# A change to a kernel

A Trainium2 kernel in raw Bass for eight cores. Each change is traced through the code before it is run; then its result is given, and at the end why.

## The inputs

From the reference program:

~~~python
D_MODEL = 1024
BATCH = 16
SEQ = 2048
DEPTH = 1
SB_HEADS = 8
SB_HEAD_DIM = 64
MLA_HEADS = 8
MLA_NOPE_DIM = 64
MLA_ROPE_DIM = 32
MLA_V_DIM = 64
Q_LORA_RANK = 384
KV_LORA_RANK = 256
D_FF = 2816
CONV_WIDTH = 3
BLOCK_Q = 128
ROPE_BASE = 10000.0
EPS = 1e-6
SB_WIDTH = SB_HEADS * SB_HEAD_DIM
MLA_WIDTH = MLA_HEADS * MLA_V_DIM
MIX_WIDTH = SB_WIDTH + MLA_WIDTH
IN_COLS = 3 * SB_WIDTH + Q_LORA_RANK + KV_LORA_RANK + MLA_ROPE_DIM
MLA_QK_DIM = MLA_NOPE_DIM + MLA_ROPE_DIM
def setup_inputs(seed: int = 0) -> dict:
    key = jax.random.key(seed)
    ks = jax.random.split(key, 20)
    f32 = jnp.float32
    def nrm(k, shape, fan_in):
        return jax.random.normal(k, shape, f32) * (fan_in ** -0.5)
    def gain(k, shape):
        return 1.0 + 0.02 * jax.random.normal(k, shape, f32)
    x = jax.random.normal(ks[0], (BATCH, SEQ, D_MODEL), f32)
    offset = jax.random.randint(ks[1], (BATCH, 1), 0, 1024, dtype=jnp.int32)
    positions = (jnp.arange(SEQ, dtype=jnp.int32)[None, :] + offset).astype(jnp.int32)
    return {
        "x": x,
        "positions": positions,
        "g_mix": gain(ks[2], (DEPTH, D_MODEL)),
        "w_in": nrm(ks[3], (DEPTH, D_MODEL, IN_COLS), D_MODEL),
        "g_cq": gain(ks[4], (DEPTH, Q_LORA_RANK)),
        "w_uq": nrm(ks[5], (DEPTH, Q_LORA_RANK, MLA_HEADS * MLA_QK_DIM), Q_LORA_RANK),
        "g_ckv": gain(ks[6], (DEPTH, KV_LORA_RANK)),
        "w_ukv": nrm(ks[7], (DEPTH, KV_LORA_RANK, MLA_HEADS * (MLA_NOPE_DIM + MLA_V_DIM)), KV_LORA_RANK),
        "g_sb_out": gain(ks[8], (DEPTH, SB_WIDTH)),
        "g_mla_out": gain(ks[9], (DEPTH, MLA_WIDTH)),
        "w_out": nrm(ks[10], (DEPTH, MIX_WIDTH, D_MODEL), MIX_WIDTH),
        "g_ffn": gain(ks[11], (DEPTH, D_MODEL)),
        "w_up": nrm(ks[12], (DEPTH, D_MODEL, 2 * D_FF), D_MODEL),
        "conv_w": nrm(ks[13], (DEPTH, CONV_WIDTH, 2 * D_FF), CONV_WIDTH),
        "conv_b": 0.01 * jax.random.normal(ks[14], (DEPTH, 2 * D_FF), f32),
        "w_down": nrm(ks[15], (DEPTH, D_FF, D_MODEL), D_FF),
        "g_final": gain(ks[16], (D_MODEL,)),
    }
~~~

## The kernel

This version passes the check below. Parts that the changes do not touch are left out, as marked.

~~~python
import contextlib
import math
import numpy as np
import ml_dtypes
import concourse.bass as bass
import concourse.mybir as mybir
from concourse.bass_utils import run_bass_kernel_spmd
F32 = mybir.dt.float32
BF16 = mybir.dt.bfloat16
I32 = mybir.dt.int32
U8 = mybir.dt.uint8
AF = mybir.ActivationFunctionType
ALU = mybir.AluOpType
D = 1024
NCORES = 8
EPS = 1e-6
DFF = 2816
NJ = DFF // 128
# ... lines 19 to 26 left out
class Arena:
    def __init__(self, ap, limit):
        self.ap, self.off, self.limit = ap, 0, limit
    def take(self, shape, dt):
        esz = {F32: 4, BF16: 2, I32: 4}[dt]
        free = 1
# ... lines 33 to 47 left out
        self.at = {}
    def use(self, key, bank, takers=1):
        self.filled[bank] += 1
        before = self.taken[bank]
        self.taken[bank] += takers
        self.at[key] = (bank, before, self.filled[bank], self.taken[bank])
class Tally:
    def __init__(self):
        self.n, self.at = 0, {}
    def add(self, key):
        self.n += 1
        self.at[key] = self.n
def build_program(S, NSEQ):
    NB = S // 128
    NT = S // 512
    NU = NSEQ * NT
# ... lines 64 to 66 left out
        return nc.dram_tensor(name, list(shape), dt, kind="ExternalInput").ap()
# ... lines 68 to 100 left out
    SBP = [sb_pieces(T) for T in range(NT)]
# ... lines 102 to 106 left out
    def y_mp(u):
        st = [] if 0 <= u < NU else [("none", -1, 0)] * 25
# ... lines 109 to 116 left out
    def y_up(u):
        st = [("hc", u, 0)] if u % NT else []
        for j in range(NJ + 1):
            if j < NJ:
                st.append(("ug", u, j))
            if j:
                st.append(("cv", u, j - 1))
            if j < NJ:
                st += [("uv", u, j), ("cg", u, j)]
            if j:
                st.append(("gt", u, j - 1))
        return st
    def y_dense(u):
        n, p, d = u + 1, u - 1, u - 2
# ... lines 131 to 149 stand in the diff
        def placed(items, cost):
            total = sum(cost) or 1
            at, out = 0, []
# ... lines 153 to 157 left out
        py = placed(ys, [COST.get(it[0], 1) for it in ys])
        return [it for _, it in sorted(px + py, key=lambda p: p[0])]
# ... lines 160 to 166 left out
    def x_ml(u):
        p = MLP[u % NT]
# ... lines 169 to 172 left out
        return out
    ORDER = y_dense(-1)
    for u in range(NU):
# ... lines 176 to 183 stand in the diff
    slab_no, slab_end, slab_src = {}, [], []
    sb_no, sb_list = {}, []
    a_no, a_list = {}, []
    kv_no, kv_end = {}, []
    ny = 0
    def ybank(key, takers=1):
        nonlocal ny
        bk.use(key, 5 + ny % 3, takers)
        ny += 1
    def slab(item, group, row, end):
        slab_no.setdefault(item, []).append(len(slab_end))
        slab_end.append(end)
        slab_src.append((group, row))
# ... lines 197 to 202 stand in the diff
            if s0 is not None:
                pair, hh, kb, ql = ps[s0]
                sb_no[(u, s0)] = len(sb_list)
                sb_list.append((u, s0))
                bk.use((u, "z", s0), s0 % 4)
                if hh == 0 and kb == 4 * T + 3:
                    lkz_c.add((u, pair, 0))
                    lkz_c.add((u, pair, 1))
                    kv_no[(u, "s", pair)] = len(kv_end)
                    kv_end.append((u, "o", pair))
            if s3 is not None and ps[s3][2] > 0:
                lks_c.add((u, s3))
        elif kind == "sb":
            ps = SBP[T]
            _, s1, s2, s3, s4 = lags(i, len(ps), 5)
# ... lines 218 to 242 left out
        elif kind in TRN:
            if kind == "norm":
                xseq.add((u, i))
# ... lines 246 to 249 left out
            xn_c.add((kind, u, i))
        elif kind in ("tr", "ctr", "otr", "htr"):
            ybank((u, kind, i))
        elif kind == "c":
# ... lines 254 to 261 stand in the diff
            ybank((u, "qk", i), 2 if i < 4 else 1)
        elif kind == "v":
            if i == 0:
                slab(it, "in", 4, (u, "v", 3))
                slab(it, "in", 5, (u, "v", 3))
            ybank((u, "v", i))
# ... lines 268 to 282 left out
        elif kind in ("ug", "uv"):
# ... lines 284 to 286 left out
        elif kind in ("cg", "cv"):
# ... lines 288 to 297 left out
    at = bk.at
# ... lines 299 to 305 left out
    with contextlib.ExitStack() as es:
        def sbt(name, shape, dt):
            return es.enter_context(nc.sbuf_tensor(name, list(shape), dt))
        def sem(name):
            return es.enter_context(nc.semaphore(name))
# ... lines 311 to 315 left out
        stat = arena.take([128, 96], F32)
        so = [arena.take([128, 8], F32) for _ in range(4)]
# ... lines 318 to 320 left out
        kr_tm = arena.take([128, 4, 32], F32)
# ... lines 322 to 336 left out
        o_sb = [arena.take([128, 4, 512], BF16) for _ in range(2)]
        o_ml = arena.take([128, 4, 512], BF16)
# ... lines 339 to 350 left out
        xt = [xt_flat[:, i * D:(i + 1) * D] for i in range(2)]
        oT = xt_flat.bitcast(BF16).rearrange("p (a b) -> p a b", a=8)
        x1 = arena.take([128, 4, D], F32)
# ... lines 354 to 367 left out
        junk = th[1].bitcast(BF16)
# ... lines 369 to 379 left out
        full = [sem("full%d" % i) for i in range(8)]
        free = [sem("free%d" % i) for i in range(8)]
        k_cbf, k_invf, k_cw, k_gmix, k_gcb, k_gob, k_gffn, k_gfin = (
            sem(n) for n in ("k_cbf", "k_invf", "k_cw", "k_gmix", "k_gcb", "k_gob", "k_gffn", "k_gfin"))
        k_qz, k_vone = sem("k_qz"), sem("k_vone")
        l_c = [sem("l_c%d" % i) for i in range(WSLOTS)]
        st_w = [sem("st_w%d" % i) for i in range(WSLOTS)]
        l_pos = sem("l_pos")
        l_w = [sem("l_w%d" % i) for i in range(WSLOTS)]
        l_k = [sem("l_k%d" % i) for i in range(2)]
        l_v = [sem("l_v%d" % i) for i in range(2)]
        l_xt = [sem("l_xt%d" % i) for i in range(2)]
        l_x1 = [sem("l_x1_%d" % i) for i in range(4)]
# ... lines 393 to 404 stand in the diff
        n_av = 0
        for u, what, p in a_list:
            T = u % NT
            if what == "s":
                pair, hh, kb, ql = SBP[T][p]
                end = (u, "o", pair) if kb == 0 and hh == 1 else None
            else:
                h, kb, ql = MLP[T][p]
                end = (u, "mo", h) if kb == 0 else None
# ... lines 414 to 418 left out
        def is_full(eng, key):
            i, _, n, _ = at[key]
            eng.wait_ge(full[i], n)
            return banks[i]
        def is_taken(eng, key):
            i, _, _, n = at[key]
            eng.wait_ge(free[i], n)
        def freed(key):
            return free[at[key][0]]
        def wait_sp(eng, u, p):
            eng.wait_ge(d_sp, sp_c.at[(u, p)])
# ... lines 430 to 456 left out
        def wait_conv(eng, u, j, half):
            b, T = divmod(u, NT)
            if T:
                eng.wait_ge((d_cg, d_cv)[half], (b * (NT - 1) + T - 1) * NJ + j + 1)
            else:
                is_taken(eng, (u, ("ug", "uv")[half], j))
        class Own:
            def __init__(self, eng, sem_):
                self.eng, self.sem, self.n = eng, sem_, 0
            def settle(self, ins):
                ins.then_inc(self.sem)
                self.n += 1
                self.eng.wait_ge(self.sem, self.n)
        def tensor_program(pe):
            pe.wait_ge(k_cbf, 16)
            def fill(key):
                i, n, _, _ = at[key]
                if n:
                    pe.wait_ge(free[i], n)
# ... lines 476 to 481 left out
            for it in ORDER:
# ... lines 483 to 485 left out
                if kind == "sa":
                    ps = SBP[T]
                    s0 = lags(i, len(ps), 1)[0]
                    if s0 is not None:
                        pair, hh, kb, ql = ps[s0]
# ... lines 491 to 502 left out
                elif kind == "sb":
                    ps = SBP[T]
                    _, _, s2, _, s4 = lags(i, len(ps), 5)
                    if s2 is not None:
                        pair, hh, kb, ql = ps[s2]
# ... lines 508 to 513 left out
                        if two:
                            pe.wait_ge(d_lks, lks_c.at[(u, s2 - 2)])
                            ins = pe.matmul(p[:, 0:n], lhsT=nones, rhs=LKS[(pair % 2) * 2 + hh][:, ql:512], start=False, stop=True, skip_group_check=True)
                        ins.then_inc(full[at[(u, "c", s2)][0]])
                    if s4 is not None:
                        pair, hh, kb, ql = ps[s4]
# ... lines 520 to 568 left out
                elif kind in ("tr", "otr", "htr"):
                    key = (u, kind, i)
                    src = {"tr": "norm", "otr": "on", "htr": "hn"}[kind]
                    ptr = fill(key)[:].bitcast(BF16)
                    pe.wait_ge(d_xn, xn_c.at[(src, u, i)])
# ... lines 574 to 577 left out
                elif kind == "c":
# ... lines 579 to 581 left out
                    pa, pb_ = fill((u, "ca", i)), fill((u, "cb", i))
# ... lines 583 to 586 left out
                    ins.then_inc(full[at[(u, "ca", i)][0]])
                    for kc in range(8):
                        ins = pe.matmul(pb_[:, 0:256], lhsT=hT[:, kc, i * 128:(i + 1) * 128], rhs=w1[:, kc, 80:336], start=(kc == 0), stop=(kc == 7))
                    ins.then_inc(full[at[(u, "cb", i)][0]])
# ... lines 591 to 628 left out
                elif kind == "mC":
# ... lines 630 to 633 left out
                    pe.wait_ge(d_kcp, kcp_c.at[(u, i)])
# ... lines 635 to 661 left out
                elif kind == "dn":
# ... lines 663 to 665 left out
                    if i == 0:
                        pe.wait_ge(d_gt, gt_c.at[(u, NJ - 1)])
                    p = fill((u, "dn", i))
                    for j in range(NJ):
                        ins = pe.matmul(p[:, 0:256], lhsT=gT[:, j, blk * 128:(blk + 1) * 128], rhs=wd[j // 11][:, j % 11, :], start=(j == 0), stop=(j == NJ - 1))
# ... lines 671 to 676 stand in the diff
                    ins = act.activation(out=dst, in_=src, func=AF.Copy)
                else:
                    ins = act.activation(out=dst, in_=src, func=AF.Copy, scale=scale)
                ins.then_inc(freed(key))
# ... lines 681 to 689 stand in the diff
                b, T = divmod(u, NT)
                if kind == "sa":
                    ps = SBP[T]
                    s1 = lags(i, len(ps), 2)[1]
                    if s1 is not None:
# ... lines 695 to 699 left out
                        act.activation(out=e_sb[g % 2][:, 0:n], in_=p[:, 0:n], func=AF.Exp).then_inc(freed((u, "z", s1)))
                elif kind == "sb":
                    ps = SBP[T]
                    _, s1, _, s3, _ = lags(i, len(ps), 5)
                    if s3 is not None:
# ... lines 705 to 708 left out
                        act.activation(out=a_sb[k % 4][:, 0:n], in_=p[:, 0:n], func=AF.Exp).then_inc(freed((u, "c", s3)))
                    if s1 is not None:
# ... lines 711 to 713 left out
                        if g >= 3:
                            u3, p3 = sb_list[g - 3]
                            is_full(act, (u3, "c", p3))
                            if (u3, p3) in lks_c.at:
                                act.wait_ge(d_lks, lks_c.at[(u3, p3)])
                        act.activation(out=sp_sb[g % 3][:, 0:n], in_=e_sb[g % 2][:, 0:n], func=AF.Ln, bias=1.0).then_inc(d_sp)
                elif kind == "ma":
                    ps = MLP[T]
                    s1 = lags(i, len(ps), 2)[1]
                    if s1 is not None:
# ... lines 724 to 727 left out
                        act.activation(out=a_sb[k % 4][:, 0:n], in_=p[:, 0:n], func=AF.Exp, scale=MLA_SCALE).then_inc(freed((u, "mz", s1)))
                elif kind == "tab":
                    for bb in range(NSEQ):
# ... lines 731 to 760 stand in the diff
                    p = banks[at[key][0]]
# ... lines 762 to 771 stand in the diff
                    blk, g = divmod(i, 2)
                    m = u * 8 + i
                    s = i % 2
# ... lines 775 to 777 left out
                    act.activation(out=qr, in_=qv[:, :, 64:96], func=AF.Copy).then_inc(d_qr)
                    if i >= 2:
                        is_full(act, (u, "mtr", i - 2))
# ... lines 781 to 787 stand in the diff
                    act.wait_ge(st_v, 16 * (u + 1))
                    act.wait_ge(st_k, 16 * (u + 1))
# ... lines 790 to 796 stand in the diff
                        for pair in range(4):
                            is_taken(act, (u, "o", pair))
# ... lines 799 to 816 stand in the diff
                    key = (u, "ug" if half == 0 else "uv", i)
                    cj = i * 2 + half
                    dst = (cg if half == 0 else cv)[i % 2]
                    p = is_full(act, key)
                    if u * NJ + i >= 2:
                        act.wait_ge(d_gt, u * NJ + i - 1)
                    act.activation(out=dst, in_=p[:], func=AF.Identity, scale=cw[:, cj, 2:3], bias=cw[:, cj, 3:4]).then_inc(d_lin)
                    if T < NT - 1:
                        if i == 0 and half == 0 and T:
                            act.wait_ge(d_hc, b * (NT - 1) + T)
                        act.activation(out=halo[:, cj, :], in_=p[:, 510:512], func=AF.Copy).then_inc(d_hal)
                elif kind == "gt":
# ... lines 829 to 843 stand in the diff
                is_full(dve, key)
                if scale is None:
                    ins = dve.tensor_copy(dst, src)
                else:
                    ins = dve.tensor_scalar(out=dst, in0=src, scalar1=scale, scalar2=None, op0=ALU.mult)
                ins.then_inc(freed(key))
            def evac_tr(key, dst, parts):
                p = banks[at[key][0]][:].bitcast(BF16)[:, 0:parts * 128]
# ... lines 852 to 857 stand in the diff
                return xn[xn_slot[k]]
            dve.wait_ge(k_gmix, 16)
            for it in ORDER:
                kind, u, i = it[0], it[1], it[2]
                b, T = divmod(u, NT)
                if kind == "sa":
                    ps = SBP[T]
                    s3 = lags(i, len(ps), 4)[3]
                    if s3 is not None:
                        pair, hh, kb, ql = ps[s3]
                        if kb > 0:
# ... lines 869 to 872 left out
                            if kb == 4 * T + 3:
                                dve.wait_ge(d_lkz, lkz_c.at[(u, pair, hh)])
                            else:
                                dve.wait_ge(d_lks, lks_c.at[(u, s3 - 2)])
                            mul(lk[:, ql:512], lk[:, ql:512], sp_sb[g % 3][:, 0:512 - ql], ALU.add).then_inc(d_lks)
                elif kind == "sb":
                    ps = SBP[T]
                    s4 = lags(i, len(ps), 5)[4]
                    if s4 is not None and ps[s4][1] == 1 and ps[s4][2] == 0:
                        pair = ps[s4][0]
                        if u >= 2 and pair == 0:
                            dve.wait_ge(d_xn, xn_c.at[("on", u - 2, 3)])
                        evac((u, "o", pair), o_sb[u % 2][:, :, pair * 128:(pair + 1) * 128], banks[4][:].rearrange("p (a b) -> p a b", a=4))
                elif kind == "mb":
                    ps = MLP[T]
                    s2 = lags(i, len(ps), 3)[2]
                    if s2 is not None and ps[s2][1] == 0:
# ... lines 890 to 892 left out
                        if u >= 1 and h == 0:
                            dve.wait_ge(d_xn, xn_c.at[("on", u - 1, 3)])
                        rs = rec[h % 4]
                        own.settle(dve.reciprocal(rs, ov[:, :, 64]))
                        mul(o_ml[:, :, h * 64:(h + 1) * 64], ov[:, :, 0:64], rs.unsqueeze(2).to_broadcast([128, 4, 64])).then_inc(freed(key))
                elif kind == "tab":
                    dve.wait_ge(k_invf, 16)
                    for bb in range(NSEQ):
                        dve.wait_ge(l_pos, 16 * (bb + 1))
                        own.settle(dve.tensor_copy(posf, posi))
                        own.settle(mul(ang, invf.unsqueeze(1).to_broadcast([128, NB, 16]), posf.unsqueeze(2).to_broadcast([128, NB, 16])))
                        for which, shift in ((0, 0.0), (1, 0.25)):
                            own.settle(dve.tensor_scalar(out=rt0, in0=ang, scalar1=1.0 / TWO_PI, scalar2=shift, op0=ALU.mult, op1=ALU.add))
                            own.settle(dve.tensor_copy(ki, rt0))
                            own.settle(dve.tensor_copy(rt0, ki))
                            if bb or which:
                                dve.wait_ge(d_trig, 2 * bb + which)
                            own.settle(dve.scalar_tensor_tensor(out=rt1, in0=rt0, scalar=-CW1, in1=ang, op0=ALU.mult, op1=ALU.add))
                            own.settle(dve.scalar_tensor_tensor(out=rt1, in0=rt0, scalar=-CW2, in1=rt1, op0=ALU.mult, op1=ALU.add))
# ... lines 912 to 931 stand in the diff
                        key = (u, nm, i)
                        p = is_full(dve, key)
# ... lines 934 to 945 stand in the diff
                    x1v, x2v = kr_tm[:, :, 0:16], kr_tm[:, :, 16:32]
                    mul(rq[0], x1v, cs)
                    own.settle(mul(rq[1], x2v, sn))
                    mul(kro[:, :, 0:16], rq[0], rq[1], ALU.subtract)
                    mul(rq[2], x2v, cs)
                    own.settle(mul(rq[3], x1v, sn))
                    mul(kro[:, :, 16:32], rq[2], rq[3], ALU.add).then_inc(d_kro)
                elif kind == "qk":
                    key = (u, "qk", i)
                    p = banks[at[key][0]]
# ... lines 956 to 966 stand in the diff
                    blk, g = divmod(i, 2)
                    m = u * 8 + i
# ... lines 969 to 975 left out
                    own.settle(mul(rq[1], qr[:, :, 16:32], sinb))
                    mul(qtm[s][:, :, 64:80], rq[0], rq[1], ALU.subtract)
                    mul(rq[2], qr[:, :, 16:32], cosb)
                    own.settle(mul(rq[3], qr[:, :, 0:16], sinb))
                    mul(qtm[s][:, :, 80:96], rq[2], rq[3], ALU.add).then_inc(d_qtm)
# ... lines 981 to 983 left out
                        if u:
                            dve.wait_ge(st_vm, 16 * u)
# ... lines 986 to 992 stand in the diff
                    dve.wait_ge(st_v, 16 * (u + 1))
                    dve.wait_ge(st_k, 16 * (u + 1))
# ... lines 995 to 1011 stand in the diff
                    key = (u, "op", i)
                    if half == 0:
                        dve.wait_ge(l_x1[blk], 16 * (u + 1))
# ... lines 1015 to 1029 stand in the diff
                    own.settle(mul(hc[:, :, 0], halo[:, :, 1], cw[:, :, 1]))
                    own.settle(mul(hc[:, :, 1], halo[:, :, 0], cw[:, :, 0]))
                    own.settle(mul(hc[:, :, 0], hc[:, :, 0], hc[:, :, 1], ALU.add))
                    mul(hc[:, :, 1], halo[:, :, 1], cw[:, :, 0]).then_inc(d_hc)
                    dve.wait_ge(d_hc, b * (NT - 1) + T)
                elif kind in ("cg", "cv"):
# ... lines 1036 to 1038 left out
                    dst = (cg if half == 0 else cv)[i % 2]
# ... lines 1040 to 1042 left out
                    dve.wait_ge(d_lin, lin_c.at[(u, i, half)])
                    if T < NT - 1:
                        dve.wait_ge(d_hal, hal_c.at[(u, i, half)])
                    own.settle(dve.scalar_tensor_tensor(out=dst[:, 1:512], in0=p[:, 0:511], scalar=w1, in1=dst[:, 1:512], op0=ALU.mult, op1=ALU.add))
                    ins = dve.scalar_tensor_tensor(out=dst[:, 2:512], in0=p[:, 0:510], scalar=w0, in1=dst[:, 2:512], op0=ALU.mult, op1=ALU.add)
                    ins.then_inc(freed(key))
                    if T:
                        is_taken(dve, key)
                        mul(dst[:, 0:2], dst[:, 0:2], hc[:, cj, :], ALU.add).then_inc(done)
                elif kind == "gt":
                    dve.wait_ge(d_th, u * NJ + i + 1)
                    s = i % 2
                    dve.scalar_tensor_tensor(out=cg[s], in0=th[s], scalar=1.0, in1=cg[s], op0=ALU.add, op1=ALU.mult).then_inc(d_sg)
                elif kind == "dn":
                    q, blk = divmod(i, 4)
                    key = (u, "dn", i)
                    p = is_full(dve, key)
                    xs = x1[:, blk, q * 256:(q + 1) * 256]
                    dve.scalar_tensor_tensor(out=xs, in0=p[:, 0:256], scalar=0.5, in1=xs, op0=ALU.mult, op1=ALU.add).then_inc(freed(key))
                elif kind == "en":
                    n = u * 4 + i
# ... lines 1064 to 1070 stand in the diff
            nw = 0
            def weights():
                nonlocal nw
# ... lines 1074 to 1083 left out
            for it in ORDER:
                kind, u, i = it[0], it[1], it[2]
                b, T = divmod(u, NT)
                if kind == "sa":
                    ps = SBP[T]
                    s0 = lags(i, len(ps), 1)[0]
                    if s0 is not None and ps[s0][1] == 0 and ps[s0][2] == 4 * T + 3:
                        pair = ps[s0][0]
                        gp = u * 4 + pair
                        if gp >= 2:
# ... lines 1094 to 1097 left out
                            pool.wait_ge(d_lks, lks_c.at[(u2, (pair2 + 1) * n2 - 3)])
                        for hh in range(2):
                            pool.memset(LKS[(pair % 2) * 2 + hh], 0.0).then_inc(d_lkz)
                elif kind == "mB":
                    blk, g = divmod(i, 2)
                    if i == 0:
                        pool.wait_ge(d_kro, u + 1)
# ... lines 1105 to 1107 left out
                elif kind == "gt":
                    n = u * NJ + i
                    pool.wait_ge(d_sg, n + 1)
                    wait_conv(pool, u, i, 1)
                    pool.tensor_tensor(out=gT[:, i, :], in0=cg[i % 2], in1=cv[i % 2], op=ALU.mult).then_inc(d_gt)
                done.update(ends_of(it))
                weights()
        def sync_program(sp):
# ... lines 1116 to 1160 left out
            for it in ORDER:
# ... lines 1162 to 1164 left out
                if kind == "xload":
                    n = u * 4 + i
                    tb = T * 4 + i
                    if n >= 2:
                        sp.wait_ge(d_xn, xn_c.at[("norm", (n - 2) // 4, (n - 2) % 4)])
                    if i < 2 and u >= 3:
                        is_full(sp, (u - 3, "op", 7))
                    sp.dma_start(out=xt[n % 2], in_=x_d[b, tb * 128:(tb + 1) * 128, :]).then_inc(l_xt[n % 2], 16)
# ... lines 1173 to 1215 left out
                elif kind == "xl":
# ... lines 1217 to 1219 left out
                    sp.dma_start(out=x1[:, i, :], in_=x_d[b, tb * 128:(tb + 1) * 128, :]).then_inc(l_x1[i], 16)
                elif kind == "en":
                    tb = T * 4 + i
                    sp.wait_ge(d_y, u * 4 + i + 1)
                    sp.dma_start(out=out_d[b, tb * 128:(tb + 1) * 128, :], in_=x1[:, i, :]).then_inc(st_y[i], 16)
                done.update(ends_of(it))
                weights()
            for i in range(4):
                sp.wait_ge(st_y[i], 16 * NU)
# ... lines 1229 to 1286 left out
def kernel(**inputs):
    x = np.asarray(inputs["x"], np.float32)
    pos = np.asarray(inputs["positions"], np.int32)
    B, S, _ = x.shape
# ... lines 1291 to 1308 left out
~~~

## The check

Each version is built for the chip and then run in the instruction-level simulator with its race detector on. The run must end, and the outputs must be finite and agree with the reference within bounds. A version can fail by a data race, a semaphore race, a deadlock, NaN or inf, wrong values, a read of memory that it has not written, or a refusal by the build. The simulator fills memory that was never written with NaN and refuses most reads of bytes that still belong to an earlier tile.

## Change 1, to the kernel above

~~~diff
--- before.py
+++ after.py
@@ -131,19 +131,19 @@
         mp = y_mp(u)
         st = [("xload", n, 0), ("xload", n, 1)] + mp[:3] + [("dn", d, 0)] + mp[3:9] + [("dn", d, 1)] + mp[9:15]
         st += [("dn", d, 2)] + mp[15:] + [("dn", d, 3)]
-        st += [("dn", d, 4), ("norm", n, 0), ("xload", n, 2), ("dn", d, 5), ("tr", n, 0),
-               ("norm", n, 1), ("xload", n, 3), ("dn", d, 6), ("tr", n, 1), ("dn", d, 7),
+        st += [("qn", n, 0), ("dn", d, 4), ("qn", n, 1), ("norm", n, 0), ("xload", n, 2), ("dn", d, 5), ("tr", n, 0),
+               ("norm", n, 1), ("xload", n, 3), ("dn", d, 6), ("qn", n, 2), ("tr", n, 1), ("dn", d, 7), ("qn", n, 3),
                ("norm", n, 2), ("dn", d, 8), ("tr", n, 2), ("dn", d, 9), ("norm", n, 3), ("tab", n, 0), ("dn", d, 10),
-               ("tr", n, 3), ("dn", d, 11), ("dn", d, 12), ("dn", d, 13), ("c", n, 0), ("dn", d, 14),
-               ("en", d, 0), ("c", n, 1), ("ctr", n, 0), ("dn", d, 15), ("en", d, 1),
-               ("c", n, 2), ("ctr", n, 1), ("en", d, 2), ("c", n, 3), ("ctr", n, 2), ("en", d, 3)]
+               ("tr", n, 3), ("dn", d, 11), ("dn", d, 12), ("dn", d, 13), ("qe", d, 0), ("c", n, 0), ("dn", d, 14),
+               ("en", d, 0), ("qe", d, 1), ("c", n, 1), ("ctr", n, 0), ("dn", d, 15), ("en", d, 1), ("qe", d, 2),
+               ("c", n, 2), ("ctr", n, 1), ("en", d, 2), ("qe", d, 3), ("c", n, 3), ("ctr", n, 2), ("en", d, 3)]
         st += [("xl", p, i) for i in range(4)]
-        st += [("qk", n, 4), ("ctr", n, 3), ("on", p, 0), ("qk", n, 5), ("otr", p, 0),
-               ("krope", n, 0), ("on", p, 1), ("qk", n, 6), ("otr", p, 1), ("qk", n, 7), ("kstore", n, 0),
-               ("on", p, 2), ("op", p, 0), ("otr", p, 2), ("qk", n, 0), ("on", p, 3), ("op", p, 1),
+        st += [("qo", p, 0), ("qk", n, 4), ("ctr", n, 3), ("on", p, 0), ("qo", p, 1), ("qk", n, 5), ("otr", p, 0),
+               ("krope", n, 0), ("on", p, 1), ("qo", p, 2), ("qk", n, 6), ("otr", p, 1), ("qk", n, 7), ("kstore", n, 0),
+               ("on", p, 2), ("qo", p, 3), ("op", p, 0), ("otr", p, 2), ("qk", n, 0), ("on", p, 3), ("op", p, 1),
                ("otr", p, 3), ("qk", n, 1), ("op", p, 2), ("op", p, 3), ("op", p, 4), ("qk", n, 2), ("op", p, 5),
-               ("qk", n, 3), ("op", p, 6), ("hn", p, 0), ("op", p, 7), ("htr", p, 0),
-               ("hn", p, 1), ("v", n, 0), ("htr", p, 1), ("hn", p, 2), ("v", n, 1),
+               ("qh", p, 0), ("qk", n, 3), ("op", p, 6), ("hn", p, 0), ("qh", p, 1), ("op", p, 7), ("htr", p, 0),
+               ("hn", p, 1), ("qh", p, 2), ("v", n, 0), ("htr", p, 1), ("hn", p, 2), ("qh", p, 3), ("v", n, 1),
                ("htr", p, 2), ("hn", p, 3), ("v", n, 2), ("htr", p, 3), ("v", n, 3), ("vstore", n, 0)]
         return [it for it in st if 0 <= it[1] < NU and (it[0] != "tab" or it[1] == 0)]
     def woven(xs, ys):
@@ -176,8 +176,12 @@
         ORDER += woven(x_sb(u), y_dense(u))
         ORDER += woven(x_ml(u), y_up(u - 1) if u >= 1 else [])
     ORDER += y_dense(NU) + y_up(NU - 1) + y_dense(NU + 1)
+    def on_scalar(kind, u, i):
+        turn = {"mC": u, "qo": u + 1, "otr": u + 1, "qh": u + 1, "htr": u + 1}.get(kind, u - 1)
+        light = turn < 0 or turn >= NU or turn % NT < 2
+        return kind in ("c", "qe") or light and (kind in ("qn", "qo", "qh") or i % 2 == 0)
     bk = Banks()
-    xseq, sp_c, lks_c, lkz_c, kcp_c, xn_c, gt_c, lin_c, hal_c = (Tally() for _ in range(9))
+    xseq, sp_c, lks_c, lkz_c, kcp_c, xn_c, gt_c, lin_c, hal_c, ms_c, msv_c, rs_c = (Tally() for _ in range(12))
     xn_slot, xn_before = {}, {}
     xn_ring = []
     TRN = {"norm": "tr", "on": "otr", "hn": "htr"}
@@ -197,6 +201,9 @@
     for it in ORDER:
         kind, u, i = it[0], it[1], it[2]
         b, T = divmod(u, NT)
+        if kind in ("qn", "c", "qo", "qh", "qe"):
+            (ms_c if on_scalar(*it[:3]) else msv_c).add(it[:3])
+            rs_c.add(it[:3])
         if kind == "sa":
             ps = SBP[T]
             s0, _, _, s3 = lags(i, len(ps), 4)
@@ -254,8 +261,8 @@
             if i == 0:
                 slab(it, "c", 0, (u, "ca", 3))
                 slab(it, "c", 1, (u, "cb", 3))
-            ybank((u, "ca", i), 2)
-            ybank((u, "cb", i), 2)
+            ybank((u, "ca", i))
+            ybank((u, "cb", i))
         elif kind == "qk":
             if i % 2 == 0:
                 slab(it, "in", i // 2, (u, "qk", i + 1))
@@ -393,12 +400,11 @@
         st_k, st_v, st_km, st_vm = sem("st_k"), sem("st_v"), sem("st_km"), sem("st_vm")
         st_y = [sem("st_y%d" % i) for i in range(4)]
         s_act, s_dve = sem("s_act"), sem("s_dve")
-        d_rms, d_xn, d_crms, d_kro = (
-            sem(n) for n in ("d_rms", "d_xn", "d_crms", "d_kro"))
+        d_ms, d_msv, d_rs, d_krc, d_xn, d_kro = (sem(n) for n in ("d_ms", "d_msv", "d_rs", "d_krc", "d_xn", "d_kro"))
         d_trv, d_trig = sem("d_trv"), sem("d_trig")
         d_sp, d_lkz, d_lks, d_av = (sem(n) for n in ("d_sp", "d_lkz", "d_lks", "d_av"))
         d_qr, d_qtm, d_mcopy, d_kcp = (sem(n) for n in ("d_qr", "d_qtm", "d_mcopy", "d_kcp"))
-        d_oms, d_hms, d_yms, d_y = (sem(n) for n in ("d_oms", "d_hms", "d_yms", "d_y"))
+        d_y = sem("d_y")
         d_lin, d_cg, d_cv, d_th, d_sg, d_gt, d_hc, d_hal = (
             sem(n) for n in ("d_lin", "d_cg", "d_cv", "d_th", "d_sg", "d_gt", "d_hc", "d_hal"))
         a_end = []
@@ -671,6 +677,20 @@
                     ins.then_inc(full[at[(u, "dn", i)][0]])
         def scalar_program(act):
             own = Own(act, s_act)
+            squares = 0
+            def square(**k):
+                nonlocal squares
+                if squares:
+                    act.wait_ge(d_ms, squares)
+                squares += 1
+                return act.activation(func=AF.Square, **k)
+            def rstd(k, t, w):
+                if on_scalar(*k):
+                    act.wait_ge(d_ms, ms_c.at[k])
+                else:
+                    act.wait_ge(d_msv, msv_c.at[k])
+                own.settle(act.activation(out=t[:, w:2 * w], in_=t[:, 0:w], func=AF.Ln, bias=EPS))
+                act.activation(out=t[:, 2 * w:3 * w], in_=t[:, w:2 * w], func=AF.Exp, scale=-0.5).then_inc(d_rs)
             def evac(key, dst, src, scale=None):
                 is_full(act, key)
                 if scale is None:
@@ -681,9 +701,6 @@
             def evac_tr(key, dst, parts):
                 p = banks[at[key][0]][:].bitcast(BF16)[:, 0:parts * 128]
                 evac(key, dst, p.rearrange("p (a b) -> p a b", a=parts))
-            def rstd(dst, mid, src):
-                own.settle(act.activation(out=mid, in_=src, func=AF.Ln, bias=EPS))
-                return act.activation(out=dst, in_=mid, func=AF.Exp, scale=-0.5)
             act.wait_ge(k_cw, 16)
             for it in ORDER:
                 kind, u, i = it[0], it[1], it[2]
@@ -731,30 +748,34 @@
                         for which, dst in ((0, sin_t[bb]), (1, cos_t[bb])):
                             act.wait_ge(d_trv, 2 * bb + which + 1)
                             act.activation(out=dst, in_=rt1, func=AF.Sin).then_inc(d_trig)
-                elif kind == "norm":
+                elif kind == "qn" and on_scalar(kind, u, i):
                     n = xseq.at[(u, i)] - 1
                     c = (n % 8) * 4
-                    if u >= 3 and i == 0:
+                    if u >= 3:
                         act.wait_ge(d_sg, (u - 2) * NJ)
                     act.wait_ge(l_xt[n % 2], 16 * (n // 2 + 1))
-                    own.settle(act.activation(out=junk, in_=xt[n % 2], func=AF.Square, scale=D ** -0.5, accum_out=stat[:, c:c + 1]))
-                    rstd(stat[:, c + 2:c + 3], stat[:, c + 1:c + 2], stat[:, c:c + 1]).then_inc(d_rms)
-                elif kind == "tr" and i % 2 == 0:
+                    square(out=junk, in_=xt[n % 2], scale=D ** -0.5, accum_out=stat[:, c:c + 1]).then_inc(d_ms)
+                elif kind == "norm":
+                    c = ((xseq.at[(u, i)] - 1) % 8) * 4
+                    rstd(("qn", u, i), stat[:, c:c + 4], 1)
+                elif kind in ("hn", "en"):
+                    c = (32 if kind == "hn" else 64) + ((u * 4 + i) % 4) * 4
+                    rstd(("qh" if kind == "hn" else "qe", u, i), stat[:, c:c + 4], 1)
+                elif kind == "on":
+                    rstd(("qo", u, i), so[i], 2)
+                elif kind == "tr" and on_scalar(kind, u, i):
                     evac_tr((u, "tr", i), hT[:, :, i * 128:(i + 1) * 128], 8)
                 elif kind == "c":
                     scs = sc[i % 2]
                     pa = is_full(act, (u, "ca", i))
-                    act.activation(out=junk[:, 0:384], in_=pa[:, 0:384], func=AF.Square, scale=384 ** -0.5, accum_out=scs[:, 0:1])
                     if u:
                         act.wait_ge(d_kro, u)
-                    act.activation(out=kr_tm[:, i, :], in_=pa[:, 384:416], func=AF.Copy).then_inc(freed((u, "ca", i)))
+                    act.activation(out=kr_tm[:, i, :], in_=pa[:, 384:416], func=AF.Copy).then_inc(d_krc)
+                    square(out=junk[:, 0:384], in_=pa[:, 0:384], scale=384 ** -0.5, accum_out=scs[:, 0:1])
                     pb_ = is_full(act, (u, "cb", i))
-                    ins = act.activation(out=junk[:, 512:768], in_=pb_[:, 0:256], func=AF.Square, scale=256 ** -0.5, accum_out=scs[:, 1:2])
-                    ins.then_inc(freed((u, "cb", i)))
-                    is_cb = at[(u, "cb", i)]
-                    act.wait_ge(free[is_cb[0]], is_cb[3] - 1)
-                    rstd(scs[:, 4:6], scs[:, 2:4], scs[:, 0:2]).then_inc(d_crms)
-                elif kind == "ctr" and i % 2 == 0:
+                    act.activation(out=junk[:, 512:768], in_=pb_[:, 0:256], func=AF.Square, scale=256 ** -0.5, accum_out=scs[:, 1:2]).then_inc(d_ms)
+                    rstd(("c", u, i), scs, 2)
+                elif kind == "ctr" and on_scalar(kind, u, i):
                     evac_tr((u, "ctr", i), cT[:, :, i * 128:(i + 1) * 128], 5)
                 elif kind == "qk":
                     key = (u, "qk", i)
@@ -762,10 +783,10 @@
                     if i < 4:
                         act.wait_ge(k_qz, 2)
                         evac(key, Qz[u % 2][0:64, 2 * i, :], p[0:64, :], SB_SCALE)
-                    elif i % 2 == 0:
+                    elif on_scalar(kind, u, i):
                         act.wait_ge(st_km, 16 * u) if u else None
                         evac(key, kst[:, i - 4, :], p[:])
-                elif kind == "v" and i % 2 == 0:
+                elif kind == "v" and on_scalar(kind, u, i):
                     key = (u, "v", i)
                     evac(key, vst[:, :, i * 128:(i + 1) * 128], banks[at[key][0]][:].rearrange("p (a b) -> p a b", a=4))
                 elif kind == "mB":
@@ -781,7 +802,7 @@
                     act.activation(out=qtm[s][:, :, 0:64], in_=qv[:, :, 0:64], func=AF.Copy).then_inc(freed((u, "mq", i)))
                     kvv = is_full(act, (u, "mkv", i))[:, :].rearrange("p (h d) -> p h d", h=4)
                     act.activation(out=ktm[s][:, :, 0:64], in_=kvv[:, :, 0:64], func=AF.Copy).then_inc(d_mcopy)
-                elif kind == "mC" and i % 2 == 0:
+                elif kind == "mC" and on_scalar(kind, u, i):
                     blk, g = divmod(i, 2)
                     key = (u, "mtr", i)
                     is_full(act, key)
@@ -790,7 +811,7 @@
                     ptr = banks[at[key][0]][:].bitcast(BF16)
                     act.activation(out=Qm[0:96, g * 4:g * 4 + 4, blk * 128:(blk + 1) * 128], in_=ptr[0:96, 0:512].rearrange("p (a b) -> p a b", a=4), func=AF.Copy)
                     act.activation(out=kmst[0:96, g * 4:g * 4 + 4, blk * 128:(blk + 1) * 128], in_=ptr[0:96, 512:1024].rearrange("p (a b) -> p a b", a=4), func=AF.Copy).then_inc(freed(key))
-                elif kind == "on":
+                elif kind == "qo" and on_scalar(kind, u, i):
                     if i == 0:
                         if u >= 1:
                             act.wait_ge(d_sg, u * NJ)
@@ -799,18 +820,15 @@
                         for h in range(8):
                             is_taken(act, (u, "mo", h))
                     sos = so[i]
-                    act.activation(out=junk[:, 0:512], in_=o_sb[u % 2][:, i, :], func=AF.Square, scale=512 ** -0.5, accum_out=sos[:, 0:1])
-                    own.settle(act.activation(out=junk[:, 512:1024], in_=o_ml[:, i, :], func=AF.Square, scale=512 ** -0.5, accum_out=sos[:, 1:2]))
-                    rstd(sos[:, 4:6], sos[:, 2:4], sos[:, 0:2]).then_inc(d_oms)
-                elif kind == "otr" and i % 2 == 0:
+                    square(out=junk[:, 0:512], in_=o_sb[u % 2][:, i, :], scale=512 ** -0.5, accum_out=sos[:, 0:1])
+                    act.activation(out=junk[:, 512:1024], in_=o_ml[:, i, :], func=AF.Square, scale=512 ** -0.5, accum_out=sos[:, 1:2]).then_inc(d_ms)
+                elif kind == "otr" and on_scalar(kind, u, i):
                     evac_tr((u, "otr", i), oT[:, :, i * 128:(i + 1) * 128], 8)
-                elif kind == "hn":
-                    n = u * 4 + i
-                    c = 32 + (n % 4) * 4
+                elif kind == "qh" and on_scalar(kind, u, i):
+                    c = 32 + ((u * 4 + i) % 4) * 4
                     is_taken(act, (u, "op", 4 + i))
-                    own.settle(act.activation(out=junk, in_=x1[:, i, :], func=AF.Square, scale=D ** -0.5, accum_out=stat[:, c:c + 1]))
-                    rstd(stat[:, c + 2:c + 3], stat[:, c + 1:c + 2], stat[:, c:c + 1]).then_inc(d_hms)
-                elif kind == "htr" and i % 2 == 0:
+                    square(out=junk, in_=x1[:, i, :], scale=D ** -0.5, accum_out=stat[:, c:c + 1]).then_inc(d_ms)
+                elif kind == "htr" and on_scalar(kind, u, i):
                     evac_tr((u, "htr", i), hF[:, :, i * 128:(i + 1) * 128], 8)
                 elif kind in ("cg", "cv"):
                     half = 0 if kind == "cg" else 1
@@ -829,15 +847,14 @@
                     wait_conv(act, u, i, 0)
                     if u * NJ + i >= 2:
                         act.wait_ge(d_sg, u * NJ + i - 1)
+                    if i == 1 and squares:
+                        act.wait_ge(d_ms, squares)
                     act.activation(out=th[i % 2], in_=cg[i % 2], func=AF.Tanh, scale=0.5).then_inc(d_th)
-                elif kind == "en":
-                    n = u * 4 + i
-                    c = 64 + (n % 4) * 4
-                    if i == 0:
-                        act.wait_ge(d_sg, (u + 1) * NJ)
+                elif kind == "qe":
+                    c = 64 + ((u * 4 + i) % 4) * 4
+                    act.wait_ge(d_sg, (u + 1) * NJ)
                     is_taken(act, (u, "dn", 12 + i))
-                    own.settle(act.activation(out=junk, in_=x1[:, i, :], func=AF.Square, scale=D ** -0.5, accum_out=stat[:, c:c + 1]))
-                    rstd(stat[:, c + 2:c + 3], stat[:, c + 1:c + 2], stat[:, c:c + 1]).then_inc(d_yms)
+                    square(out=junk, in_=x1[:, i, :], scale=D ** -0.5, accum_out=stat[:, c:c + 1]).then_inc(d_ms)
         def vector_program(dve):
             own = Own(dve, s_dve)
             def evac(key, dst, src, scale=None):
@@ -852,6 +869,8 @@
                 evac(key, dst, p.rearrange("p (a b) -> p a b", a=parts))
             def mul(out, a, b_, op=ALU.mult):
                 return dve.tensor_tensor(out=out, in0=a, in1=b_, op=op)
+            def square(out, src, n, ms):
+                return dve.scalar_tensor_tensor(out=out, in0=src, scalar=1.0 / n, in1=src, op0=ALU.mult, op1=ALU.mult, accum_out=ms)
             def xn_free(k):
                 if xn_before[k] is not None:
                     is_full(dve, xn_before[k])
@@ -912,20 +931,27 @@
                             if which == 1:
                                 own.settle(dve.tensor_scalar(out=rt1, in0=rt1, scalar1=math.pi / 2, scalar2=None, op0=ALU.add))
                             dve.tensor_scalar(out=rt1, in0=rt1, scalar1=PI_SAFE, scalar2=-PI_SAFE, op0=ALU.min, op1=ALU.max).then_inc(d_trv)
+                elif kind == "qn" and not on_scalar(kind, u, i):
+                    n = xseq.at[(u, i)] - 1
+                    c = (n % 8) * 4
+                    dve.wait_ge(l_xt[n % 2], 16 * (n // 2 + 1))
+                    square(xn_free(("norm", u, i)), xt[n % 2], D, stat[:, c:c + 1]).then_inc(d_msv)
                 elif kind == "norm":
                     n = xseq.at[(u, i)] - 1
                     c = (n % 8) * 4
-                    dve.wait_ge(d_rms, n + 1)
                     dst = xn_free(it)
+                    dve.wait_ge(d_rs, rs_c.at[("qn", u, i)])
+                    if on_scalar("qn", u, i):
+                        dve.wait_ge(l_xt[n % 2], 16 * (n // 2 + 1))
                     dve.scalar_tensor_tensor(out=dst, in0=xt[n % 2], scalar=stat[:, c + 2:c + 3], in1=gmix, op0=ALU.mult, op1=ALU.mult).then_inc(d_xn)
-                elif kind == "tr" and i % 2 == 1:
+                elif kind == "tr" and not on_scalar(kind, u, i):
                     evac_tr((u, "tr", i), hT[:, :, i * 128:(i + 1) * 128], 8)
                 elif kind == "c":
                     n = u * 4 + i
                     scs = sc[i % 2]
                     if n == 0:
                         dve.wait_ge(k_gcb, 16)
-                    dve.wait_ge(d_crms, n + 1)
+                    dve.wait_ge(d_rs, rs_c.at[("c", u, i)])
                     if i >= 2:
                         is_full(dve, (u, "ctr", i - 2))
                     for nm, lo, hi, s_ in (("ca", 0, 384, 4), ("cb", 384, 640, 5)):
@@ -934,12 +960,12 @@
                         ins = dve.scalar_tensor_tensor(out=cn[i % 2][:, lo:hi], in0=p[:, 0:hi - lo], scalar=scs[:, s_:s_ + 1],
                                                        in1=gcb[:, lo:hi], op0=ALU.mult, op1=ALU.mult)
                         ins.then_inc(freed(key))
-                elif kind == "ctr" and i % 2 == 1:
+                elif kind == "ctr" and not on_scalar(kind, u, i):
                     evac_tr((u, "ctr", i), cT[:, :, i * 128:(i + 1) * 128], 5)
                 elif kind == "krope":
                     if u == 0:
                         dve.wait_ge(d_trig, 2 * NSEQ)
-                    is_taken(dve, (u, "ca", 3))
+                    dve.wait_ge(d_krc, u * 4 + 4)
                     if u:
                         dve.wait_ge(d_kcp, kcp_c.at[(u - 1, 7)])
                     cs, sn = cos_t[b][:, 4 * T:4 * T + 4, :], sin_t[b][:, 4 * T:4 * T + 4, :]
@@ -956,11 +982,11 @@
                     if i < 4:
                         dve.wait_ge(k_qz, 2)
                         evac(key, Qz[u % 2][64:128, 2 * i + 1, :], p[64:128, :], SB_SCALE)
-                    elif i % 2 == 1:
+                    elif not on_scalar(kind, u, i):
                         if u:
                             dve.wait_ge(st_km, 16 * u)
                         evac(key, kst[:, i - 4, :], p[:])
-                elif kind == "v" and i % 2 == 1:
+                elif kind == "v" and not on_scalar(kind, u, i):
                     key = (u, "v", i)
                     evac(key, vst[:, :, i * 128:(i + 1) * 128], banks[at[key][0]][:].rearrange("p (a b) -> p a b", a=4))
                 elif kind == "mB":
@@ -986,7 +1012,7 @@
                     dve.wait_ge(d_mcopy, m + 1)
                     kvv = banks[at[key][0]][:, :].rearrange("p (h d) -> p h d", h=4)
                     dve.tensor_copy(vmst4[:, g * 4:g * 4 + 4, blk, 0:64], kvv[:, :, 64:128]).then_inc(freed(key))
-                elif kind == "mC" and i % 2 == 1:
+                elif kind == "mC" and not on_scalar(kind, u, i):
                     blk, g = divmod(i, 2)
                     key = (u, "mtr", i)
                     is_full(dve, key)
@@ -995,17 +1021,26 @@
                     ptr = banks[at[key][0]][:].bitcast(BF16)
                     dve.tensor_copy(Qm[0:96, g * 4:g * 4 + 4, blk * 128:(blk + 1) * 128], ptr[0:96, 0:512].rearrange("p (a b) -> p a b", a=4))
                     dve.tensor_copy(kmst[0:96, g * 4:g * 4 + 4, blk * 128:(blk + 1) * 128], ptr[0:96, 512:1024].rearrange("p (a b) -> p a b", a=4)).then_inc(freed(key))
+                elif kind == "qo" and not on_scalar(kind, u, i):
+                    if i == 0:
+                        for pair in range(4):
+                            is_taken(dve, (u, "o", pair))
+                        for h in range(8):
+                            is_taken(dve, (u, "mo", h))
+                    dst = xn_free(("on", u, i))
+                    square(dst[:, 0:512], o_sb[u % 2][:, i, :], 512, so[i][:, 0:1])
+                    square(dst[:, 512:1024], o_ml[:, i, :], 512, so[i][:, 1:2]).then_inc(d_msv)
                 elif kind == "on":
                     if u == 0 and i == 0:
                         dve.wait_ge(k_gob, 16)
                     sos = so[i]
-                    dve.wait_ge(d_oms, u * 4 + i + 1)
                     dst = xn_free(it)
+                    dve.wait_ge(d_rs, rs_c.at[("qo", u, i)])
                     for half, src in ((0, o_sb[u % 2]), (1, o_ml)):
                         ins = dve.scalar_tensor_tensor(out=dst[:, half * 512:(half + 1) * 512], in0=src[:, i, :], scalar=sos[:, 4 + half:5 + half],
                                                        in1=gob[:, half * 512:(half + 1) * 512], op0=ALU.mult, op1=ALU.mult)
                     ins.then_inc(d_xn)
-                elif kind == "otr" and i % 2 == 1:
+                elif kind == "otr" and not on_scalar(kind, u, i):
                     evac_tr((u, "otr", i), oT[:, :, i * 128:(i + 1) * 128], 8)
                 elif kind == "op":
                     half, blk = divmod(i, 4)
@@ -1015,15 +1050,19 @@
                     p = is_full(dve, key)
                     xs = x1[:, blk, half * 512:(half + 1) * 512]
                     mul(xs, p[:], xs, ALU.add).then_inc(freed(key))
+                elif kind == "qh" and not on_scalar(kind, u, i):
+                    c = 32 + ((u * 4 + i) % 4) * 4
+                    is_taken(dve, (u, "op", 4 + i))
+                    square(xn_free(("hn", u, i)), x1[:, i, :], D, stat[:, c:c + 1]).then_inc(d_msv)
                 elif kind == "hn":
                     n = u * 4 + i
                     if n == 0:
                         dve.wait_ge(k_gffn, 16)
                     c = 32 + (n % 4) * 4
-                    dve.wait_ge(d_hms, n + 1)
                     dst = xn_free(it)
+                    dve.wait_ge(d_rs, rs_c.at[("qh", u, i)])
                     dve.scalar_tensor_tensor(out=dst, in0=x1[:, i, :], scalar=stat[:, c + 2:c + 3], in1=gffn, op0=ALU.mult, op1=ALU.mult).then_inc(d_xn)
-                elif kind == "htr" and i % 2 == 1:
+                elif kind == "htr" and not on_scalar(kind, u, i):
                     evac_tr((u, "htr", i), hF[:, :, i * 128:(i + 1) * 128], 8)
                 elif kind == "hc":
                     dve.wait_ge(d_hal, (b * (NT - 1) + T) * NJ * 2)
@@ -1064,7 +1103,7 @@
                     if n == 0:
                         dve.wait_ge(k_gfin, 16)
                     c = 64 + (n % 4) * 4
-                    dve.wait_ge(d_yms, n + 1)
+                    dve.wait_ge(d_rs, rs_c.at[("qe", u, i)])
                     dve.scalar_tensor_tensor(out=x1[:, i, :], in0=x1[:, i, :], scalar=stat[:, c + 2:c + 3], in1=gfin, op0=ALU.mult, op1=ALU.mult).then_inc(d_y)
         def pool_program(pool):
             done = set()
~~~

### Trace

1. Hunks in order.
- `y_dense`: adds items `qn`, `qe`, `qo`, `qh` (squares) ahead of `norm`, `en`, `on`, `hn`.
- `on_scalar` and tallies `ms_c`, `msv_c`, `rs_c`, filled at `qn`, `c`, `qo`, `qh`, `qe` in ORDER.
- Banks of `ca` and `cb`: takers go from 2 to 1.
- Semaphores: `d_ms`, `d_msv`, `d_rs`, `d_krc` replace `d_rms`, `d_crms`, `d_oms`, `d_hms`, `d_yms`.
- ScalarE: `square` and `rstd` helpers; `qn`/`qo`/`qh`/`qe` square into `junk` (= `th[1]`); `norm`/`on`/`hn`/`en` become `rstd` only; evacuations follow `on_scalar`; `gt` with i=1 waits on `d_ms`.
- VectorE: squares into the xn slot with `accum_out`; waits move to `d_rs`; `krope` waits `d_krc`.

2. Is the `d_ms` count right? `square` runs once per item on ScalarE except `c`, whose second ACTIVATE carries `.then_inc(d_ms)` in place of the first. That is one increment per tallied item, in ORDER, so `ms_c` agrees. `d_msv` likewise has one increment per VectorE item, `qo` on its second square.

3. Are `ca` and `cb` freed too early with one taker? ScalarE reads `pa` for `kr_tm` and a square, and `pb_` for the second square carrying `d_ms`. `rstd` waits on `d_ms`, and VectorE frees the bank only after its `d_rs` wait. ScalarE is a strict FIFO queue in the Trainium skill's TensorE page, and the earlier code already counts on a later ACTIVATE's increment to cover an earlier one (the `Qm` and `kmst` copies). Nothing reads the bank after the free.

4. `kr_tm`: `d_krc` reaches u*4+4 after the four `c` items of u, and `krope` waits for that number. The rewrite is held by `act.wait_ge(d_kro, u)`. Closed.

5. Could a square overwrite `th[1]` while VectorE's `gt` still reads it? Before `y_dense(v)` the last `y_up` is v-2, so (v-1)*NJ increments of `d_sg` are needed. `qn` with u=v+1 waits (u-2)*NJ, the same. With `qn` on VectorE (u%4 = 3 or 0 if NT=4), `c` has no such wait, but `qe(d,0)` stands before `c(n,0)` and waits (d+1)*NJ = (v-1)*NJ. `qo` waits u*NJ with u=v-1, and `qh` follows it under the same turn. In the other direction, `gt` i=1 waits for all squares, and `y_up` holds none.

6. Are the xn slots free at the earlier write? The ring size is in left-out lines. If it is two, `qn(n,2)` needs `tr(n,0)`, `qn(n,3)` needs `tr(n,1)`, `qo(p,2)` needs `otr(p,0)` and `qh(p,2)` needs `htr(p,0)`; each stands earlier in the list. The junk written there is overwritten by the norm on the same engine, behind `d_msv` and `d_rs`.

7. Store waits lost with moved `mC`: `mC(v)` and `v(n=v+1)` both have turn v, so on a heavy turn VectorE does both and still meets `st_v`. `kst` has its own `st_km` wait on both engines.

8. `accum_out` on `scalar_tensor_tensor`: 1/n * x * x, fp32 accumulator column. The Trainium skill does not say how that accumulator combines, only that VectorE ops may write one, so no fault is claimed.

9. Does `rs_c` agree with the order in which `d_rs` rises? `rs_c` numbers the square items; `d_rs` rises where `rstd` runs, at `norm`, `c`, `on`, `hn`, `en`. For `qn`/`norm`, `qo`/`on` and `qh`/`hn` both orders are the same. For the others the list reads `("qe", d, 0), ("c", n, 0), ("dn", d, 14), ("en", d, 0), ("qe", d, 1), ("c", n, 1), ("ctr", n, 0), ("dn", d, 15), ("en", d, 1)`. With K increments before it, `rs_c` gives `qe0`=K+1, `c0`=K+2, `qe1`=K+3, `c1`=K+4. The increments come as `c0`=K+1, `en0`=K+2, `c1`=K+3, `en1`=K+4. The orders are swapped.

10. Can VectorE then read a stale rstd? At `c0` it waits for K+2, which includes `en0`'s Exp; at `en0` it waits K+1, already passed. Values are right. The effect is another one: VectorE at `c(n,0)` now waits until ScalarE has passed `en(d,0)`.

11. Can ScalarE get there while VectorE stands at `c0`? The pair first exists at v=2 (n=3, d=0). `en0`'s own `rstd` needs only `d_ms`, already due. But `woven(x_sb(u), y_dense(u))` places `sa` and `sb` items between y items by cost. The list has over 100 y items. With four pairs, two halves and 4T+4 key blocks, T=2 has 96 pieces, about 200 x items, and T=3 has 128, about 264. The stretch from `c0` to `en0` holds a `c` and a `dn` of 22 matmuls; even counted as plain items it gets three or more x items, and by work about ten. The `COST` values are left out.

12. Follow those x items, taking lag k to mean piece i-k. Let VectorE have done `sa` up to index i0: `d_lks` covers pieces to i0-3. ScalarE's `sb` at i writes `sp_sb[g % 3]` and, at g-3, runs `act.wait_ge(d_lks, lks_c.at[(u3, p3)])`, piece i-4. At i=i0+2 that is i0-2, which only VectorE's `sa(i0+2)` supplies, after `c0`. TensorE's `sb` stops too at `pe.wait_ge(d_lks, lks_c.at[(u, s2 - 2)])`. So with two x rounds between `c0` and `en0`, ScalarE waits for VectorE and VectorE for ScalarE.

13. The next pair is tighter. From `c1` to `en1` stand `ctr0` and `dn15`. The y banks rotate over three: ca1, cb1, ctr0, dn15, so `dn15` takes the bank of `ca1`, freed only by VectorE's `c1`. TensorE halts at `dn15`; an x item placed a further round after it starves ScalarE before `en1`. This gives a second way into the cycle.

14. Ranking: no unordered access was found, and the values would be right if it ran. The one finding is the swapped `rs_c` numbering, which turns into a circular wait in the dense section at v=2 or v=3, on every schedule since each engine's order is fixed. The reservation is the unseen `COST`, which sets how many x items fall in the stretch. The forecast is a deadlock.

Verdict before the run: it deadlocks (chance of passing: 13 in 100).

### Result

The version deadlocked.

~~~text
DeadlockException: Deadlock detected!
simulate(): machine quiescent with 5 timeline(s) still parked — deadlock:
  Core 0: ACT waits for DVE, DVE waits for ACT.
  Core 0: ACT is stuck at I-26854 (EventSemaphore, just before kernel.py:736): d_lks (Sem169) is 124 and must be >= 125. DVE I-37943 (TensorTensor, kernel.py:871) would add 1, but comes 8 instructions after I-37935, where DVE is stuck; 451 more instructions would add to it.
  Core 0: DVE is stuck at I-37935 (EventSemaphore, just before kernel.py:960): d_rs (Sem161) is 37 and must be >= 38. ACT I-26869 (Activation, kernel.py:693) would add 1, but comes 15 instructions after I-26854, where ACT is stuck; 122 more instructions would add to it.
  Core 0: SP is stuck at I-45530 (EventSemaphore, just before kernel.py:1263): d_y (Sem175) is 0 and must be >= 1. DVE I-37958 (TensorScalarPtr, kernel.py:1107) would add 1, but comes 23 instructions after I-37935, where DVE is stuck; 31 more instructions would add to it.
  Core 0: PL is stuck at I-44557 (EventSemaphore, just before kernel.py:1151): d_sg (Sem180) is 22 and must be >= 23. DVE I-38333 (TensorScalarPtr, kernel.py:1094) would add 1, but comes 398 instructions after I-37935, where DVE is stuck; 153 more instructions would add to it.
  Core 0: PE is stuck at I-4985 (EventSemaphore, just before kernel.py:522): d_lks (Sem169) is 124 and must be >= 125. DVE I-37943 (TensorTensor, kernel.py:871) would add 1, but comes 8 instructions after I-37935, where DVE is stuck; 451 more instructions would add to it.
~~~

## Trying a fix

Steps 9 to 12 found it. K is 36: ScalarE's `c0` raises `d_rs` (Sem161) to 37, but `rs_c` asks 38, `en0`'s Exp at I-26869. ScalarE stops before it for `d_lks` (Sem169) 125. A repair must number `rs_c` where `rstd` runs.

~~~diff
--- before.py
+++ after.py
@@ -204,5 +204,6 @@
         if kind in ("qn", "c", "qo", "qh", "qe"):
             (ms_c if on_scalar(*it[:3]) else msv_c).add(it[:3])
-            rs_c.add(it[:3])
+        if kind in ("norm", "c", "on", "hn", "en"):
+            rs_c.add(({"norm": "qn", "on": "qo", "hn": "qh", "en": "qe"}.get(kind, kind), u, i))
         if kind == "sa":
             ps = SBP[T]
~~~

Each `rs_c` number now equals the count after its own `rstd`, so VectorE at `c0` asks 37 and needs nothing from `en0`. The keys stay those looked up, and `ms_c` and `msv_c` are unchanged. Remaining risks are what the deadlock hid: junk written into ring slots whose size is left out, the single takers of `ca` and `cb`, and the engine switch on heavy turns. The printed waits appear to cover each. Chance of passing: 85 in 100.

The patched version passed the check.

The pass confirms that numbering at the root items ends the cycle and that no fault lay behind it in the simulator; the patched version was not run on a chip. The patch cures: it changes wait counts alone and gives up no part of the change. `ms_c` and `msv_c` are filled where their squares run, so they need no mending. The ring size and engine switch were not tested alone. The try's "must number `rs_c` where `rstd` runs" is too strict: separate semaphores for `c` and `en`, as before the change, would also keep the two orders apart.

## Why change 1 failed

The rule comes from the code: a tally must follow the order of the increments it counts. Before the change `c` and `en` had semaphores of their own, `d_crms` and `d_yms`, each raised and awaited in the order of one kind of item, so no interleaving could shift a number. The shared `d_rs` removed that protection.

A chip would hang too (not run): each engine follows its own stream, by the Trainium skill's architecture page, and the waits form a cycle.

The trace in hindsight. The forecast was right, by the real cause, and step 9 decided it.

Step 12 is false in one detail, "which only VectorE's `sa(i0+2)` supplies": by its own lags `sa` at i supplies piece i-3, so piece i0-2 comes from `sa(i0+1)`. The cycle stands. Step 2 names only `c` as the item whose second ACTIVATE carries `.then_inc(d_ms)`; `qo` on ScalarE does the same, and the count of one increment per item holds. Step 5's "u%4 = 3 or 0" takes in u = 0, whose turn of -1 is light, so its `qn` runs on ScalarE; nothing rests on that.

Steps 11 and 12 rested on the left-out `COST` and `lags`, step 6 on a guessed ring size. The result settles the first doubt: enough x items fell between `c(3,0)` and `en(0,0)`, at v=2.

Step 13's second way is likely real but was not the stop reported; in the patched version `c` waits only up to its own root, so it is gone. The pass shows no fault in the slot writes of step 6 or the accumulator of step 8 in the simulator; it does not show that the ring size is two.

To carry over. When a change splits an item into an earlier and a later half, check that each counter's tally is filled in the order in which the semaphore is incremented; filling it at the half that increments is the plain way. If it is filled at the other half and the increments of two items come in the other order than their tallies, the numbers swap. One wait then asks for a later increment than its data needs, which can close a cycle, and the other asks for an earlier one, which can let a stale read through. Here the second was covered, because VectorE's `c` had already waited for the increment of `en`.
